# A change to a kernel

A Trainium2 kernel in raw Bass. Each change is traced through the code before it is run; then its result is given, and at the end why.

## The inputs

From the reference program:

~~~python
D_MODEL = 1024
BATCH = 1
SEQ = 256
DEPTH = 2
HEAD_DIM = 64
QBLOCK = 128
ROPE_THETA = 10000.0
PLE_DIM = 256
LN_EPS = 1e-5
RMS_EPS = 1e-6
NEG = -1e30
BIG = 1e30
A_HEADS = 8
IDX_HEADS = 8
IDX_DIM = 64
DSA_TOPK_MAX = 256
B_HEADS = 8
CMP_LEN = 32
CMP_STRIDE = 16
SEL_LEN = 32
SEL_BLOCKS_MAX = 8
WINDOW = 512
C_HEADS = 16
FORGET_BIAS_INIT = 3.0
N_EXPERTS = 64
TOP_K = 8
N_GROUPS = 8
TOPK_GROUPS = 4
D_EXPERT = 256
ROUTED_SCALE = 2.5
EXPERT_BLOCK = 256
N_EVEN = (DEPTH + 1) // 2
N_ODD = DEPTH // 2
ALPHA = (2.0 * DEPTH) ** 0.25
BETA = (8.0 * DEPTH) ** -0.25
MIX_A = A_HEADS * HEAD_DIM
MIX_B = B_HEADS * HEAD_DIM
MIX_EVEN = MIX_A + MIX_B
MIX_ODD = C_HEADS * HEAD_DIM
EVEN_SPLITS = (MIX_A, HEAD_DIM, HEAD_DIM, IDX_HEADS * IDX_DIM, IDX_DIM, IDX_HEADS, MIX_B, 6 * HEAD_DIM, 3 * B_HEADS)
EVEN_COLS = sum(EVEN_SPLITS)
ODD_SPLITS = (MIX_ODD, MIX_ODD, MIX_ODD, C_HEADS)
ODD_COLS = sum(ODD_SPLITS)
kernel_name = 'hybrid_dsa_nsa_fox_moe_trunk'
~~~

The reference program's inputs, by name, type and shape:

~~~text
x: float32 [1, 256, 1024]
p: float32 [2, 1, 256, 256]
ev_w_in: float32 [1, 1024, 2144]
ev_b_gate: float32 [1, 24]
ev_cmp_pos_k: float32 [1, 32, 64]
ev_cmp_w1_k: float32 [1, 2048, 64]
ev_cmp_w2_k: float32 [1, 64, 64]
ev_cmp_pos_v: float32 [1, 32, 64]
ev_cmp_w1_v: float32 [1, 2048, 64]
ev_cmp_w2_v: float32 [1, 64, 64]
ev_w_o: float32 [1, 1024, 1024]
od_w_in: float32 [1, 1024, 3088]
od_b_f: float32 [1, 16]
od_w_o: float32 [1, 1024, 1024]
ln1_g: float32 [2, 1024]
ln1_b: float32 [2, 1024]
ln2_g: float32 [2, 1024]
ln2_b: float32 [2, 1024]
router_w: float32 [2, 1024, 64]
router_bias: float32 [2, 64]
exp_w1: float32 [2, 64, 1024, 256]
exp_w3: float32 [2, 64, 1024, 256]
exp_w2: float32 [2, 64, 256, 1024]
sh_w1: float32 [2, 1024, 256]
sh_w3: float32 [2, 1024, 256]
sh_w2: float32 [2, 256, 1024]
ple_w_gate: float32 [2, 1024, 1024]
ple_w_proj: float32 [2, 256, 1024]
ple_norm_g: float32 [2, 1024]
~~~

## The kernel

This version passes the check below. Parts that the changes do not touch are left out, as marked.

~~~python
from contextlib import ExitStack
import numpy as np
import concourse.bass as bass
from concourse import mybir
ALU = mybir.AluOpType
ACT = mybir.ActivationFunctionType
F32 = mybir.dt.float32
AX_X = mybir.AxisListType.X
P = 128
D = 1024
DC = D // P
SEQ = 256
NT = SEQ // P
# ... lines 14 to 23 left out
FOX_HEADS = 16
# ... lines 25 to 28 left out
N_CMP = (SEQ - CMP_LEN) // CMP_STRIDE + 1
CMP_PAD = 16
NE = 64
TOP_E = 8
N_GROUPS = 8
TOP_GROUPS = 4
FE = 256
ROUTED_SCALE = 2.5
QA, KA, VA, QI, KI, WI, QB, KC, VC, KS, VS, KW, VW, GB = (
# ... lines 38 to 43 stand in the diff
UNROLL = 4
C_ID = 0
C_CAUSAL = C_ID + P
C_TRI = C_CAUSAL + SEQ
C_COS = C_TRI + 2 * SEQ
C_SIN = C_COS + NT * 32
C_CCOS = C_SIN + NT * 32
C_CSIN = C_CCOS + 32
C_CBIAS = C_CSIN + 32
C_CVALID = C_CBIAS + NT * CMP_PAD
# ... lines 54 to 60 stand in the diff
    t = np.zeros((P, C_END), np.float32)
    r = np.arange(P)
    t[:, C_ID:C_ID + P] = np.eye(P)
    t[:, C_CAUSAL + P:C_CAUSAL + SEQ] = np.where(r[None, :] > r[:, None], NEG, 0.0)
    for c in range(NT):
        tok, pos = c * P + r, np.arange(SEQ)
        t[:, C_TRI + c * SEQ:C_TRI + (c + 1) * SEQ] = tok[:, None] <= pos[None, :]
    inv = 1.0 / (10000.0 ** (np.arange(0, HD, 2, dtype=np.float32) / HD))
    ang = np.arange(SEQ, dtype=np.float32)[:, None] * inv.astype(np.float32)[None, :]
    cos, sin = np.cos(ang), np.sin(ang)
    last = np.arange(N_CMP) * CMP_STRIDE + CMP_LEN - 1
    for c in range(NT):
        t[:, C_COS + 32 * c:C_COS + 32 * c + 32] = cos[c * P:(c + 1) * P]
        t[:, C_SIN + 32 * c:C_SIN + 32 * c + 32] = sin[c * P:(c + 1) * P]
        ok = np.zeros((P, CMP_PAD), bool)
        ok[:, :N_CMP] = last[None, :] <= (c * P + r)[:, None]
        t[:, C_CBIAS + CMP_PAD * c:C_CBIAS + CMP_PAD * (c + 1)] = np.where(ok, 0.0, NEG)
        t[:, C_CVALID + CMP_PAD * c:C_CVALID + CMP_PAD * (c + 1)] = ok
    t[:N_CMP, C_CCOS:C_CCOS + 32] = cos[last]
    t[:N_CMP, C_CSIN:C_CSIN + 32] = sin[last]
    for c in range(CMP_PAD):
        t[c, C_REP + c:C_REP + P:CMP_PAD] = 1.0
    for s in range(HEADS):
        t[s * CMP_PAD:(s + 1) * CMP_PAD, C_BD + slot_head(s)] = 1.0
# ... lines 85 to 90 stand in the diff
        def sb(name, *shape):
            return ctx.enter_context(nc.sbuf_tensor(name, [P, *shape], F32))
        sems = {}
        def sem(name):
            if name not in sems:
                sems[name] = ctx.enter_context(nc.semaphore(name))
            return sems[name]
        ps = ctx.enter_context(nc.psum_tensor("ps", [P, 8, 512], F32))
        ring = sb("ring", RING, SLOT)
        const = sb("const", C_END)
        x_tok = sb("x_tok", NT, D)
        xT = sb("xT", DC, SEQ)
        proj = sb("proj", NT, EVEN_COLS)
        qkT = sb("qkT", 17, SEQ)
        roped = sb("roped", NT, 2048)
        pT = sb("pT", 2, 1024)
        o_tok = sb("o_tok", NT, D)
        gb_row = sb("gb_row", 2, D)
        router_w = sb("router_w", DC, NE)
        router_b = sb("router_b", NE)
        p_tok = sb("p_tok", NT, PLE)
        bgate = sb("bgate", 24)
        fox_b = sb("fox_b", FOX_HEADS)
# ... lines 114 to 124 stand in the diff
        small_pT = small[:, 768:1024].rearrange("p (t n) -> p t n", t=NT)
        v_bd = pT[:, 0, 0:512]
        v_fox = proj[:, :, :].rearrange("p t n -> p (t n)")[:, 0:NT * D].rearrange("p (t n) -> p t n", t=NT)
        logf = small[:, 64:64 + NT * FOX_HEADS].rearrange("p (t n) -> p t n", t=NT)
        aug_k = small[:, 256:512]
# ... lines 130 to 138 stand in the diff
        coef_h = rows[:, 32:40]
        mean_var = rows[:, 40:42]
        rstd = rows[:, 42:43]
        ple_ss = rows[:, 43:45]
        best8 = rows[:, 48:56]
        gscore = rows[:, 56:64]
        gmask0 = rows[:, 64:72]
        gmax = rows[:, 72:136].rearrange("p (g e) -> p g e", g=8)
        gate_sig = rows[:, 136:184]
        cmp_m = rows[:, 184:200]
        fox_t = rows[:, 200:232]
        fox_zb = rows[:, 232:264]
        sb_ = rows[:, 264:328]
# ... lines 152 to 158 left out
        ident = const[:, C_ID:C_ID + P]
        block = ctx.enter_context(nc.Block())
        items = []
        def static_item(parts, release):
            items.append((parts, release))
        def piece(w, c0, c1):
            n = c1 - c0
            return ((0, DC * n), (DC, n), w.rearrange("(p c) n -> p c n", c=DC)[:, :, c0:c1])
        proj_pieces = {
            0: [(c, min(c + PIECE, EVEN_COLS)) for c in range(0, EVEN_COLS, PIECE)],
            1: [(3 * D, ODD_COLS)] + [(c, c + PIECE) for c in range(0, 3 * D, PIECE)],
        }
        first_item = {}
        shared_item = {}
        for L in range(DEPTH):
            w_in = a["ev_w_in"][0] if L % 2 == 0 else a["od_w_in"][0]
            w_o = a["ev_w_o"][0] if L % 2 == 0 else a["od_w_o"][0]
            first_item[L] = len(items)
            for n, (c0, c1) in enumerate(proj_pieces[L % 2]):
                static_item([piece(w_in, c0, c1)], ("proj_mm", L, n))
# ... lines 179 to 187 stand in the diff
        def release_value(rel):
            what, L, n = rel
            if what == "proj_mm":
# ... lines 191 to 198 stand in the diff
        for k, (parts, _) in enumerate(items):
# ... lines 200 to 205 stand in the diff
            eng.wait_ge(w_loaded[k % RING], loaded[k])
        UP_N = DC * FE
        DOWN0 = 2 * UP_N
        def ffn_views(slot):
            w1 = ring[:, slot, 0:UP_N].rearrange("p (c f) -> p c f", c=DC)
            w3 = ring[:, slot, UP_N:2 * UP_N].rearrange("p (c f) -> p c f", c=DC)
            w2 = ring[:, slot, DOWN0:DOWN0 + 2 * D].rearrange("p (c n) -> p c n", c=2)
            return w1, w3, w2
        @block.sync
        def _(sp):
            def ffn_load(slot, w1, w3, w2):
                up = "(p c) f -> p (c f)"
# ... lines 218 to 223 stand in the diff
                k = first_item[L]
                e0 = shared_item[L] + 1
                end = e0 + NE + 3
                while k < end:
# ... lines 228 to 237 stand in the diff
                    parts = items[k][0]
                    if parts == "shared":
                        ffn_load(k % RING, a["sh_w1"][L], a["sh_w3"][L], a["sh_w2"][L])
                    elif parts == "expert":
                        e = k - e0
                        ffn_load(k % RING, a["exp_w1"][L, e], a["exp_w3"][L, e], a["exp_w2"][L, e])
                    else:
                        for (lo, hi), (c, n), src in parts:
                            sp.dma_start(slot_view(k, n, c), src).then_inc(w_loaded[k % RING], 16)
                    k += 1
            for t in range(NT):
                sp.wait_ge(sem(f"ple_out{DEPTH - 1}"), t + 1)
                sp.dma_start(out[0, t * P:(t + 1) * P, :], x_tok[:, t, :]).then_inc(sem("out_stored"), 16)
            sp.wait_ge(sem("out_stored"), 16 * NT)
        @block.gpsimd
        def _(pool):
# ... lines 254 to 264 left out
            for L in range(DEPTH):
                if L:
                    pool.wait_ge(sem(f"router_mm{L - 1}"), NT)
                    pool.wait_ge(sem(f"router_dve{L - 1}"), NT)
                    pool.wait_ge(sem(f"pT_tp{L - 1}"), NT)
                pool.dma_start(router_w[:, :, :], a["router_w"][L].rearrange("(p c) n -> p c n", c=DC)).then_inc(sem("layer_loaded"), 16)
# ... lines 271 to 276 stand in the diff
                    pool.dma_start(gb_row[:, 1, :], a[b or g][L].partition_broadcast(P)).then_inc(sem("gb_loaded"), 16)
        UNITS = {0: [("sel", t, g) for t in range(NT) for g in range(2)]
                 + [("win", t, g) for t in range(NT) for g in range(2)]
                 + [("dsa", t, g) for t in range(NT) for g in range(2)],
                 1: [("fox", t, g) for t in range(NT) for g in range(4)]}
        BRANCH = {"sel": (20, 28, VS), "win": (20, 30, VW), "dsa": (0, 8, VA)}
# ... lines 283 to 287 left out
        def _(pe):
# ... lines 289 to 298 left out
            def attention(L):
                units = UNITS[L % 2]
                for u in range(len(units) + 2):
                    if u < len(units):
                        what, t, g = units[u]
# ... lines 304 to 306 left out
                        for s, h in enumerate(unit_slots(g)):
# ... lines 308 to 315 left out
                            else:
                                q0, k0, _ = BRANCH[what]
# ... lines 318 to 320 left out
                    if 1 <= u <= len(units):
                        v = u - 1
                        what, t, g = units[v]
# ... lines 324 to 333 left out
                    if u >= 2:
                        v = u - 2
                        what, t, g = units[v]
# ... lines 337 to 350 left out
            for L in range(DEPTH):
# ... lines 352 to 360 left out
                if L % 2 == 0:
                    for j, (c0, c1) in enumerate(proj_pieces[0]):
# ... lines 363 to 365 left out
                        for t in range(NT):
                            if j >= 2:
                                pe.wait_ge(sem(f"proj_t{t}_{L}"), j - 1)
# ... lines 369 to 372 left out
                    for m in range(4):
                        pe.wait_ge(sem(f"roped{L}"), (1, 3, 4, 5)[m])
# ... lines 375 to 432 left out
                else:
# ... lines 434 to 441 left out
                    for j in range(4):
# ... lines 443 to 445 left out
                        for half in range(2):
                            if j >= 2:
                                pe.wait_ge(sem(f"proj_t{half}_{L}"), j - 1)
# ... lines 449 to 459 left out
                    for j in range(2):
# ... lines 461 to 463 left out
                        for t in range(NT):
                            pe.wait_ge(sem(f"proj_t{t}_{L}"), j + 3)
# ... lines 466 to 480 left out
                for n in range(2):
                    k = shared_item[L] - 2 + n
                    wait_item(pe, k)
                    w = slot_view(k, PIECE, DC)
                    for t in range(NT):
                        for c in range(DC):
                            ins = pe.matmul(ps[:, 4 + 2 * t + n, :], xT[:, c, t * P:(t + 1) * P], w[:, c, :],
                                            start=(c == 0), stop=(c == DC - 1))
                        ins.then_inc(sem(f"wo_mm{L}"), 1)
                transpose_x(3 * L + 1, x_tok, lambda t: pe.wait_ge(sem(f"ln1_out{L}"), t + 1))
                wait_xT(3 * L + 1)
                pe.wait_ge(sem("layer_loaded"), 48 * (L + 1))
                for t in range(NT):
                    for c in range(DC):
                        ins = pe.matmul(ps[:, 4 + t, 0:NE], xT[:, c, t * P:(t + 1) * P], router_w[:, c, :],
# ... lines 496 to 535 stand in the diff
                        ins = pe.transpose(ps[:, 4, c * SEQ + t * P:c * SEQ + (t + 1) * P], p_tok[:, t, c::2], ident)
                    ins.then_inc(sem(f"pT_tp{L}"), 1)
                pe.wait_ge(sem(f"pT_done{L}"), 1)
                wait_item(pe, kp)
                w = slot_view(kp, D, 2)
                for t in range(NT):
                    for half in range(2):
                        for c in range(2):
                            ins = pe.matmul(ps[:, 4 + 2 * t + half, :], ple_pT[:, c, t * P:(t + 1) * P],
                                            w[:, c, half * PIECE:(half + 1) * PIECE], start=(c == 0), stop=(c == 1))
                    ins.then_inc(sem(f"ple_mm{L}"), 1)
                transpose_x(3 * L + 2, x_tok, lambda t: pe.wait_ge(sem(f"ln2_out{L}"), t + 1))
# ... lines 548 to 558 left out
        def _(act):
            def copy_T(name, count):
                for t in range(NT):
                    act.wait_ge(sem("xT_tp"), count + t + 1)
                    act.activation(xT[:, 0:4, t * P:(t + 1) * P],
                                   ps[:, 2 * t, :].rearrange("p (c n) -> p c n", c=4),
                                   ACT.Copy).then_inc(sem(name), 1)
            def attention(L):
                units = UNITS[L % 2]
                for u in range(len(units) + 1):
                    if u < len(units):
                        what, t, g = units[u]
# ... lines 571 to 577 left out
                    if u >= 1:
# ... lines 579 to 584 left out
                        act.activation(pT[:, v % 2, 0:n], ps[:, 4:6, :].rearrange("p b n -> p (b n)")[:, 0:n],
                                       ACT.Copy).then_inc(sem(f"pT_copied{L}"), 1)
            rs_count = [0]
            def rsqrt_guess():
                rs_count[0] += 1
                act.wait_ge(sem("var_ready"), rs_count[0])
                act.activation(rstd, var_eps, ACT.Ln).then_inc(sem("var_ln"), 1)
                act.wait_ge(sem("var_ln"), rs_count[0])
                act.activation(rstd, rstd, ACT.Exp, scale=-0.5).then_inc(sem("rstd_guess"), 1)
            tp = 0
            for L in range(DEPTH):
                copy_T("xT_act", tp)
                tp += NT
                if L % 2 == 0:
# ... lines 599 to 603 left out
                    for need, s, d in dups[0:2]:
                        act.wait_ge(sem(f"roped{L}"), (need + 1 if need == 1 else 3))
                        act.activation(roped[:, :, d * HD:(d + 1) * HD], roped[:, :, s * HD:(s + 1) * HD], ACT.Copy)\
                           .then_inc(sem(f"dup{L}"), 1)
                    for m in range(4):
                        if m == 3:
                            for need, s, d in dups[2:4]:
                                act.wait_ge(sem(f"roped{L}"), 5)
# ... lines 612 to 614 left out
                        act.activation(qkT[:, 4 * m:4 * m + 4, :],
                                       ps[:, 2 * (m % 2):2 * (m % 2) + 2, :].rearrange("p b (c n) -> p (b c) n", c=2),
                                       ACT.Copy).then_inc(sem(f"qkT_copied{L}"), 1)
# ... lines 618 to 626 left out
                    act.activation(small_pT, ps[:, 4, 0:SEQ], ACT.Copy).then_inc(sem("cmp_pT_copied"), 1)
# ... lines 628 to 634 left out
                else:
# ... lines 636 to 645 left out
                    for j in range(2):
                        act.wait_ge(sem(f"proj_mm{L}"), NT + 8 + 2 * j + 1)
                        act.activation(v_fox[:, 0, j * PIECE:(j + 1) * PIECE], ps[:, 2 * j, :], ACT.Copy)\
# ... lines 649 to 651 left out
                tp += NT
                rsqrt_guess()
                rsqrt_guess()
                copy_T("xT_act", tp)
                tp += NT
# ... lines 657 to 675 stand in the diff
                rsqrt_guess()
                for t in range(NT):
                    act.wait_ge(sem(f"ple_mm{L}"), t + 1)
                    act.activation(roped[:, t, 0:D], ps[:, 4 + 2 * t:6 + 2 * t, :], ACT.Square,
# ... lines 680 to 690 left out
        def _(dve):
            step = [0]
            rs_count = [0]
            chain = sem("dve_step")
            def seq(ins):
                step[0] += 1
                ins.then_inc(chain, 1)
                dve.wait_ge(chain, step[0])
# ... lines 699 to 713 left out
            def attention(L):
                units = UNITS[L % 2]
                for u in range(len(units) + 2):
                    if u < len(units):
                        what, t, g = units[u]
# ... lines 719 to 734 left out
                    if u >= 2 and u % 2 == 1:
                        v = u - 2
                        what, t, g = units[v]
# ... lines 738 to 764 left out
            def rsqrt(v, scale, eps):
                rs_count[0] += 1
                dve.tensor_scalar(var_eps, v, scale, eps, ALU.mult, ALU.add).then_inc(sem("var_ready"), 1)
# ... lines 768 to 771 left out
            def layer_norm(L, which, other):
                j = 3 * L + which - 1
                for t in range(NT):
                    for half in range(2):
                        xs = x_tok[:, t, half * PIECE:(half + 1) * PIECE]
                        if which == 1:
                            dve.wait_ge(sem(f"wo_mm{L}"), NT * half + t + 1)
# ... lines 779 to 790 left out
            for L in range(DEPTH):
                copy_T("xT_dve", tp)
                tp += NT
                if L % 2 == 0:
# ... lines 795 to 800 left out
                    for groups in (((QA, 8, 0),), ((KA, 1, 8),), ((QI, 9, 10),), ((QB, 8, 20),), ((KS, 1, 28), (KW, 1, 30))):
                        for src, n, dst in groups:
                            for t in range(NT):
# ... lines 804 to 807 left out
                                if t == NT - 1 and (src, n, dst) == groups[-1]:
                                    ins.then_inc(sem(f"roped{L}"), 1)
                                else:
                                    seq(ins)
                        dve.wait_ge(sem(f"roped{L}"), 1) if groups[0][0] == QA else None
                    dve.wait_ge(sem(f"roped{L}"), 5)
# ... lines 814 to 833 left out
                    dve.tensor_tensor(gate_sig.rearrange("p (t n) -> p t n", t=NT), proj[:, :, GB:GB + 24],
                                      bgate[:, :].unsqueeze(1).to_broadcast([P, NT, 24]), ALU.add).then_inc(sem("gate_z"), 1)
# ... lines 836 to 856 left out
                    for t in range(NT):
                        sc = cmp_s[:, t, :].rearrange("p (s c) -> p s c", s=8)
                        dve.tensor_tensor(sc, sc, const[:, C_CVALID + t * CMP_PAD:C_CVALID + (t + 1) * CMP_PAD]
                                          .unsqueeze(1).to_broadcast([P, 8, CMP_PAD]), ALU.mult).then_inc(sem("cmp_p"), 1)
# ... lines 861 to 864 left out
                    for t in range(NT):
# ... lines 866 to 870 left out
                        dve.tensor_tensor(o_tok[:, t, 512:1024].rearrange("p (h d) -> p h d", h=8),
                                          ps[:, 6 + t, :].rearrange("p (h d) -> p h d", h=8),
                                          coef_h.unsqueeze(2).to_broadcast([P, 8, HD]), ALU.mult).then_inc(sem("cmp_out"), 1)
# ... lines 874 to 896 left out
                else:
# ... lines 898 to 906 left out
                    dve.tensor_tensor(logf.rearrange("p t n -> p (t n)"), z, fox_t, ALU.subtract).then_inc(sem("logf"), 1)
# ... lines 908 to 931 left out
                for t in range(NT):
                    s = sig[:, t, :]
                    dve.wait_ge(sem("router_e"), NT * L + t + 1)
# ... lines 935 to 940 left out
                    seq(dve.tensor_tensor(gscore, gmax[:, :, 0], gmax[:, :, 1], ALU.add))
# ... lines 942 to 944 left out
                    seq(dve.tensor_scalar(gscore, gscore, TAKEN, 1.0, ALU.is_equal, ALU.subtract))
                    gm = gscore.unsqueeze(2).to_broadcast([P, 8, 8])
                    seq(dve.tensor_scalar(gmask0, gscore, 1.0, None, ALU.add))
                    g0 = gmask0.unsqueeze(2).to_broadcast([P, 8, 8])
                    sb3 = sb_.rearrange("p (g e) -> p g e", g=8)
                    seq(dve.tensor_tensor(sb3, sb3, g0, ALU.mult))
                    seq(dve.scalar_tensor_tensor(sb3, gm, -NEG, sb3, ALU.mult, ALU.add))
# ... lines 952 to 993 stand in the diff
                for t in range(NT):
                    dve.wait_ge(sem(f"ple_sq{L}"), t + 1)
                    rsqrt(ple_ss[:, t:t + 1], 1.0 / D, RMS_EPS)
                    dve.wait_ge(sem("gb_loaded"), 32 * (3 * L + 3))
                    seq(dve.scalar_tensor_tensor(y_acc[:, t, :], ps[:, 4 + 2 * t:6 + 2 * t, :].rearrange("p b n -> p (b n)"),
                                                 rstd, gb_row[:, 0, :], ALU.mult, ALU.mult))
                    dve.engine_nop().then_inc(sem("gb_used"), 1)
                for t in range(NT):
                    dve.wait_ge(sem(f"ple_sig{L}"), t + 1)
                    seq(dve.tensor_tensor(y_acc[:, t, :], y_acc[:, t, :], roped[:, t, 0:D], ALU.mult))
                    seq(dve.tensor_tensor(x_tok[:, t, :], x_tok[:, t, :], y_acc[:, t, :], ALU.add))
# ... lines 1005 to 1024 left out
~~~

## The check

Each version is built for the chip and then run in the instruction-level simulator with its race detector on. The run must end, and the outputs must be finite and agree with the reference within bounds. A version can fail by a data race, a semaphore race, a deadlock, NaN or inf, wrong values, a read of memory that it has not written, or a refusal by the build. The simulator fills memory that was never written with NaN and refuses most reads of bytes that still belong to an earlier tile.

## Change 1, to the kernel above

~~~diff
--- before.py
+++ after.py
@@ -38,6 +38,9 @@
     0, 512, 576, 640, 1152, 1216, 1224, 1736, 1800, 1864, 1928, 1992, 2056, 2120)
 EVEN_COLS = 2144
 ODD_COLS = 3 * D + FOX_HEADS
+SLOTS = 64
+PAIRS = NE // 2
+LAG = 4
 RING = 4
 SLOT = 6144
 PIECE = 512
@@ -54,7 +57,8 @@
 C_REP = C_CVALID + NT * CMP_PAD
 C_BD = C_REP + P
 C_DELTA = C_BD + HEADS
-C_END = C_DELTA + FOX_HEADS // 2
+C_IOTA = C_DELTA + FOX_HEADS // 2
+C_END = C_IOTA + SLOTS
 def slot_head(s):
     return 2 * (s % 4) + s // 4
 def constant_table():
@@ -85,6 +89,7 @@
     for h in range(FOX_HEADS):
         t[64 * (h % 2) + h, C_DELTA + h // 2] = 1.0
         t[64 * (h % 2) + 32 + h, C_DELTA + h // 2] = -1.0
+    t[:, C_IOTA:C_IOTA + SLOTS] = np.arange(SLOTS)
     return t
 def build_trunk(nc, a, out):
     with ExitStack() as ctx:
@@ -114,11 +119,13 @@
         small = sb("small", 1024)
         stats = sb("stats", NT, 2, 6)
         selbias = sb("selbias", NT, SEQ)
-        gates = sb("gates", NT, 1 + NE)
+        gates = sb("gates", NT, NE)
+        rows = sb("rows", 512)
+        over_int = ctx.enter_context(nc.sbuf_tensor("over_int", [P, 1], mybir.dt.int32))[:, :]
         scores = roped[:, :, :].rearrange("p t n -> p (t n)").rearrange("p (u n) -> p u n", u=4)
         cmp_w1 = o_tok[:, :, :].rearrange("p t n -> p (t n)").rearrange("p (l f) -> p l f", l=CMP_LEN)
-        h_silu = roped[:, 0, 0:1024].rearrange("p (b n) -> p b n", b=2)
-        h_gated = roped[:, 1, 0:1024].rearrange("p (b n) -> p b n", b=2)
+        h_silu_all = roped[:, 0, 0:512]
+        h_all = roped[:, 0, 512:1024]
         y_acc = o_tok
         cmp_blk = selbias[:, :, :].rearrange("p t n -> p (t n)")[:, 0:CMP_LEN * N_CMP].rearrange("p (l c) -> p l c", l=CMP_LEN)
         cmp_s = small[:, 512:768].rearrange("p (t n) -> p t n", t=NT)
@@ -130,9 +137,21 @@
         proj_flat = proj[:, :, :].rearrange("p t n -> p (t n)")
         aug_q = proj_flat[:, NT * D:NT * D + 8 * SEQ].rearrange("p (h n) -> p h n", h=8)
         aug_d = small[:, 512:768]
+        yT = proj_flat[:, 0:1024].rearrange("p (c n) -> p c n", c=DC)
+        y_pair = proj_flat[:, 1024:2048]
+        xe = proj_flat[:, 2048:3072].rearrange("p (b c n) -> p b c n", b=2, c=DC)
+        sel = proj_flat[:, 3072:3584].rearrange("p (b t n) -> p b t n", b=2, t=NT)
+        selg = proj_flat[:, 3584:3840].rearrange("p (t n) -> p t n", t=NT)
+        selT = roped[:, 0, 1024:1536].rearrange("p (b n) -> p b n", b=2)
+        h_silu = roped[:, 0, 1536:1792].rearrange("p (b n) -> p b n", b=2)
+        h_exp = roped[:, 0, 1792:2048].rearrange("p (b n) -> p b n", b=2)
+        chosen = roped[:, 1, 0:128].rearrange("p (t n) -> p t n", t=NT)
+        place = roped[:, 1, 128:256].rearrange("p (t n) -> p t n", t=NT)
+        gates_over = roped[:, 1, 256:384].rearrange("p (t n) -> p t n", t=NT)
+        over_row = rows[:, 490:491]
+        over_all = rows[:, 491:492]
         ple_pT = pT[:, 0, 0:512].rearrange("p (c n) -> p c n", c=2)
         relu_buf = pT[:, 1, 0:512].rearrange("p (b n) -> p b n", b=2)
-        rows = sb("rows", 512)
         neg_max = rows[:, 0:8].rearrange("p (u s) -> p u s", u=2)
         denom = rows[:, 8:24].rearrange("p (u s) -> p u s", u=2)
         coef = rows[:, 24:32]
@@ -179,9 +198,9 @@
             for n in range(2):
                 static_item([piece(w_o, n * PIECE, (n + 1) * PIECE)], ("wo_mm", L, n))
             shared_item[L] = len(items)
-            items.append(("shared", ("moe_down", L, 0)))
+            items.append(("shared", ("shared_down", L, 0)))
             for e in range(NE):
-                items.append(("expert", ("moe_down", L, e + 1)))
+                items.append(("expert", ("exp_down", L, e)))
             static_item([((0, 2 * D), (2, D), a["ple_w_proj"][L].rearrange("(p c) n -> p c n", c=2))], ("ple_mm", L, 0))
             for n in range(2):
                 static_item([piece(a["ple_w_gate"][L], n * PIECE, (n + 1) * PIECE)], ("ple_mm", L, 1 + n))
@@ -191,8 +210,10 @@
                 return sem(f"proj_mm{L}"), NT * (n + 1)
             if what == "wo_mm":
                 return sem(f"wo_mm{L}"), NT * (n + 1)
-            if what == "moe_down":
-                return sem("moe_down"), L * (NE + 1) + n + 1
+            if what == "shared_down":
+                return sem("shared_down"), L + 1
+            if what == "exp_down":
+                return sem("exp_down"), L * NE + n + 1
             return sem(f"ple_mm{L}"), NT * (n + 1)
         loaded = []
         total = [0] * RING
@@ -200,6 +221,8 @@
             total[k % RING] += 16 * (3 if parts in ("shared", "expert") else len(parts))
             loaded.append(total[k % RING])
         w_loaded = [sem(f"w_loaded{s}") for s in range(RING)]
+        def pair_of(e):
+            return e // 2
         def slot_view(k, n, c):
             return ring[:, k % RING, 0:c * n].rearrange("p (c n) -> p c n", c=c)
         def wait_item(eng, k):
@@ -218,6 +241,12 @@
                 sp.dma_start(ring[:, slot, 0:UP_N], w1.rearrange(up, c=DC)).then_inc(w_loaded[slot], 16)
                 sp.dma_start(ring[:, slot, UP_N:2 * UP_N], w3.rearrange(up, c=DC)).then_inc(w_loaded[slot], 16)
                 sp.dma_start(ring[:, slot, DOWN0:DOWN0 + 2 * D], w2.rearrange(up, c=2)).then_inc(w_loaded[slot], 16)
+            def over_load(L, e):
+                up = "(p c) f -> p (c f)"
+                done = sem(f"over_loaded{L}")
+                sp.dma_start(ring[:, 0, 0:UP_N], a["exp_w1"][L, e].rearrange(up, c=DC)).then_inc(done, 16)
+                sp.dma_start(ring[:, 0, UP_N:2 * UP_N], a["exp_w3"][L, e].rearrange(up, c=DC)).then_inc(done, 16)
+                sp.dma_start(ring[:, 0, DOWN0:DOWN0 + 2 * D], a["exp_w2"][L, e].rearrange(up, c=2)).then_inc(done, 16)
             sp.dma_start(x_tok[:, :, :], a["x"][0].rearrange("(t p) n -> p t n", p=P)).then_inc(sem("x_loaded"), 16)
             sp.dma_start(const[:, :], a["const"]).then_inc(sem("const_loaded"), 16)
             for L in range(DEPTH):
@@ -228,10 +257,19 @@
                     if k == e0 + UNROLL:
                         with sp.Fori(1, NE // UNROLL) as i:
                             for u in range(UNROLL):
-                                sp.wait_ge(sem("moe_down"), i * UNROLL + (L * (NE + 1) + 2 + u - RING))
+                                sp.wait_ge(sem("exp_down"), i * UNROLL + (L * NE + 1 + u - RING))
                                 e = i * UNROLL + u
                                 ffn_load((e0 + u) % RING, a["exp_w1"][L, e], a["exp_w3"][L, e], a["exp_w2"][L, e])
                         k = e0 + NE
+                        sp.wait_ge(sem("over_flag"), L + 1)
+                        flag = sp.value_load(over_int[0:1, 0:1], min_val=0, max_val=1)
+                        with sp.If(flag > 0):
+                            sp.wait_ge(sem("exp_down"), (L + 1) * NE)
+                            over_load(L, 0)
+                            with sp.Fori(1, NE) as e:
+                                sp.wait_ge(sem(f"over_added{L}"), e)
+                                over_load(L, e)
+                            sp.wait_ge(sem(f"over_added{L}"), NE)
                         continue
                     if k >= RING:
                         sp.wait_ge(*release_value(items[k - RING][1]))
@@ -271,6 +309,9 @@
                 pool.dma_start(router_b[:, :], a["router_bias"][L].partition_broadcast(P)).then_inc(sem("layer_loaded"), 16)
                 pool.dma_start(p_tok[:, :, :], a["p"][L, 0].rearrange("(t p) n -> p t n", p=P)).then_inc(sem("layer_loaded"), 16)
                 for n, (g, b) in enumerate((("ln1_g", "ln1_b"), ("ln2_g", "ln2_b"), ("ple_norm_g", None))):
+                    if n == 1:
+                        pool.wait_ge(sem("place_max"), L + 1)
+                        pool.partition_all_reduce(over_all, over_row, P, bass.bass_isa.ReduceOp.max).then_inc(sem("place_all"), 1)
                     if 3 * L + n:
                         pool.wait_ge(sem("gb_used"), NT * (3 * L + n))
                     pool.dma_start(gb_row[:, 0, :], a[g][L].partition_broadcast(P)).then_inc(sem("gb_loaded"), 16)
@@ -496,40 +537,130 @@
                                         start=(c == 0), stop=(c == DC - 1))
                     ins.then_inc(sem(f"router_mm{L}"), 1)
                 pe.wait_ge(sem(f"router_dve{L}"), NT)
-                base = L * (NE + 1)
-                def up(n, par, slot):
+                ks = shared_item[L]
+                def up_all(slot):
                     w1, w3, _ = ffn_views(slot)
                     for b, w in enumerate((w1, w3)):
                         for f in range(2):
                             for c in range(DC):
-                                ins = pe.matmul(ps[:, 4 + 2 * par + b, f * SEQ:(f + 1) * SEQ], w[:, c, f::2],
+                                ins = pe.matmul(ps[:, 4 + b, f * SEQ:(f + 1) * SEQ], w[:, c, f::2],
                                                 xT[:, c, :], start=(c == 0), stop=(c == DC - 1))
-                    ins.then_inc(sem("moe_up"), 1)
-                def down(n, par, slot):
+                    return ins
+                def down_all(slot):
                     _, _, w2 = ffn_views(slot)
-                    pe.wait_ge(sem("moe_h"), n + 1)
-                    if base or not isinstance(n, int) or n >= 1:
-                        pe.wait_ge(sem("moe_added"), n)
                     for t in range(NT):
                         for half in range(2):
                             for f in range(2):
-                                ins = pe.matmul(ps[:, 2 * t + half, :], h_gated[:, par, f * SEQ + t * P:f * SEQ + (t + 1) * P],
+                                ins = pe.matmul(ps[:, 2 * t + half, :], h_all[:, f * SEQ + t * P:f * SEQ + (t + 1) * P],
                                                 w2[:, f, half * PIECE:(half + 1) * PIECE], start=(f == 0), stop=(f == 1))
-                    ins.then_inc(sem("moe_down"), 1)
-                ks = shared_item[L]
+                    return ins
                 wait_item(pe, ks)
-                up(base, 0, ks % RING)
-                with pe.Fori(0, NE // UNROLL) as i:
-                    for u in range(UNROLL):
+                pe.wait_ge(sem("router_e"), NT * (L + 1))
+                up_all(ks % RING).then_inc(sem("shared_up"), 1)
+                pe.wait_ge(sem(f"router_dve{L}"), NT)
+                for t in range(NT):
+                    for c in range(t + 1):
+                        ins = pe.matmul(ps[:, 6 + t, 0:NE], const[:, C_TRI + c * SEQ + t * P:C_TRI + c * SEQ + (t + 1) * P],
+                                        chosen[:, c, :], start=(c == 0), stop=(c == t))
+                ins.then_inc(sem("place_mm"), 1)
+                pe.wait_ge(sem("shared_h"), L + 1)
+                down_all(ks % RING).then_inc(sem("shared_down"), 1)
+                E0, M0 = L * NE, L * PAIRS
+                def gather(e, par, pair_par):
+                    pe.wait_ge(sem("sel_built"), pair_of(e) + (M0 + 1))
+                    pe.wait_ge(sem("xe_copied"), e + E0) if not (L == 0 and isinstance(e, int) and e == 0) else None
+                    for c in range(DC):
+                        for t in range(NT):
+                            ins = pe.matmul(ps[:, 0, c * SLOTS:(c + 1) * SLOTS], x_tok[:, t, c::DC],
+                                            sel[:, pair_par, t, par * SLOTS:(par + 1) * SLOTS], start=(t == 0), stop=(t == NT - 1))
+                    ins.then_inc(sem("gathered"), 1)
+                def exp_up(e, par, slot):
+                    w1, w3, _ = ffn_views(slot)
+                    pe.wait_ge(sem("xe_copied"), e + (E0 + 1))
+                    if not (L == 0 and isinstance(e, int) and e == 0):
+                        pe.wait_ge(sem("exp_h"), e + E0)
+                    for b, w in enumerate((w1, w3)):
+                        for f in range(2):
+                            for c in range(DC):
+                                ins = pe.matmul(ps[:, 1 + b, f * SLOTS:(f + 1) * SLOTS], w[:, c, f::2],
+                                                xe[:, par, c, :], start=(c == 0), stop=(c == DC - 1))
+                    ins.then_inc(sem("exp_up"), 1)
+                def exp_down(e, par, slot, first):
+                    _, _, w2 = ffn_views(slot)
+                    pe.wait_ge(sem("exp_h"), e + (E0 + 1))
+                    if not (L == 0 and first):
+                        pe.wait_ge(sem("y_copied"), e + E0)
+                    if par == 1:
+                        pe.wait_ge(sem("selT_copied"), pair_of(e) + (M0 + 1))
+                    for c in range(DC):
+                        for f in range(2):
+                            ins = pe.matmul(ps[:, 3, c * SLOTS:(c + 1) * SLOTS], w2[:, f, c * P:(c + 1) * P],
+                                            h_exp[:, par, f * SLOTS:(f + 1) * SLOTS], start=(f == 0), stop=(f == 1))
+                    ins.then_inc(sem("exp_down"), 1)
+                def sel_transpose(m):
+                    pe.wait_ge(sem("selg_built"), m + (M0 + 1))
+                    pe.wait_ge(sem("y_copied"), 2 * m + (E0 + 1))
+                    for t in range(NT):
+                        ins = pe.transpose(ps[:, 3, t * P:(t + 1) * P], selg[:, t, :], ident)
+                    ins.then_inc(sem("selT_tp"), 1)
+                def y_transpose(m, first):
+                    pe.wait_ge(sem("y_copied"), 2 * m + (E0 + 2))
+                    if not (L == 0 and first):
+                        pe.wait_ge(sem("yp_copied"), m + M0)
+                    for c in range(DC):
+                        ins = pe.transpose(ps[:, 4 + c // 4, (c % 4) * P:(c % 4 + 1) * P], yT[:, c, :], ident)
+                    ins.then_inc(sem("y_tp"), 1)
+                def scatter(m, t, pair_par, first):
+                    if t == 0:
+                        pe.wait_ge(sem("yp_copied"), m + (M0 + 1))
+                        pe.wait_ge(sem("selT_copied"), m + (M0 + 1))
+                    if not (L == 0 and first and t == 0):
+                        pe.wait_ge(sem("y_added"), 2 * m + (2 * M0 + t))
+                    for half in range(2):
+                        ins = pe.matmul(ps[:, 6 + half, :], selT[:, pair_par, t * P:(t + 1) * P],
+                                        y_pair[:, half * PIECE:(half + 1) * PIECE], start=True, stop=True)
+                    ins.then_inc(sem("scattered"), 1)
+                def pe_step(i, u):
+                    e = i * UNROLL + u
+                    m = i * (UNROLL // 2) + u // 2
+                    const_i = isinstance(i, int)
+                    if not const_i or e < NE:
                         slot = (ks + 1 + u) % RING
                         pe.wait_ge(w_loaded[slot], i * 48 + loaded[ks + 1 + u])
-                        if u % 2 == 0 and base == 0:
-                            pe.wait_ge(sem("moe_h"), i * UNROLL + (base + u))
-                        else:
-                            pe.wait_ge(sem("moe_h"), i * UNROLL + (base + u))
-                        up(None, (u + 1) % 2, slot)
-                        down(i * UNROLL + (base + u), u % 2, (ks + u) % RING)
-                down(base + NE, NE % 2, (ks + NE) % RING)
+                        exp_up(e, u % 2, slot)
+                    if u % 2 == 0 and (not const_i or 1 <= m <= PAIRS):
+                        sel_transpose(m - 1)
+                    if u % 2 == 1 and (not const_i or 1 <= m <= PAIRS):
+                        y_transpose(m - 1, const_i and m == 1)
+                    if not const_i or e + 1 < NE:
+                        gather(e + 1, (u + 1) % 2, ((u + 1) // 2) % 2)
+                    if not const_i or 1 <= e <= NE:
+                        exp_down(e - 1, (u + 1) % 2, (ks + u) % RING, const_i and e == 1)
+                    if u % 2 == 0 and (not const_i or 2 <= m <= PAIRS + 1):
+                        scatter(m - 2, 1, (u // 2) % 2, const_i and m == 2)
+                    if u % 2 == 1 and (not const_i or 1 <= m <= PAIRS):
+                        scatter(m - 1, 0, (u // 2 + 1) % 2, const_i and m == 1)
+                pe.wait_ge(sem("shared_added"), L + 1)
+                gather(0, 0, 0)
+                for u in range(UNROLL):
+                    pe_step(0, u)
+                with pe.Fori(1, NE // UNROLL - 1) as i:
+                    for u in range(UNROLL):
+                        pe_step(i, u)
+                for u in range(UNROLL):
+                    pe_step(NE // UNROLL - 1, u)
+                for u in range(LAG - 1):
+                    pe_step(NE // UNROLL, u)
+                pe.wait_ge(sem("y_added"), 2 * (M0 + PAIRS))
+                pe.wait_ge(sem("over_flag"), L + 1)
+                flag = pe.value_load(over_int[0:1, 0:1], min_val=0, max_val=1)
+                with pe.If(flag > 0):
+                    with pe.Fori(0, NE) as e:
+                        pe.wait_ge(sem(f"over_loaded{L}"), 48 * e + 48)
+                        up_all(0).then_inc(sem(f"over_up{L}"), 1)
+                        pe.wait_ge(sem(f"over_h{L}"), e + 1)
+                        down_all(0).then_inc(sem(f"over_down{L}"), 1)
+                    pe.wait_ge(sem(f"over_added{L}"), NE)
                 kp = ks + 1 + NE
                 for t in range(NT):
                     for c in range(2):
@@ -657,19 +788,68 @@
                 for t in range(NT):
                     act.wait_ge(sem(f"router_mm{L}"), t + 1)
                     act.activation(sig[:, t, :], ps[:, 4 + t, 0:NE], ACT.Exp, scale=-1.0).then_inc(sem("router_e"), 1)
-                base = L * (NE + 1)
-                def silu(n, par, first=False):
-                    act.wait_ge(sem("moe_up"), n + 1)
-                    if not first:
-                        act.wait_ge(sem("moe_h"), n - 1)
-                    act.activation(h_silu[:, par, :], ps[:, 4 + 2 * par, :], ACT.Silu).then_inc(sem("moe_silu"), 1)
-                silu(base, 0, first=True)
-                silu(base + 1, 1, first=(base == 0))
-                with act.Fori(0, NE // UNROLL - 1) as i:
+                act.wait_ge(sem("shared_up"), L + 1)
+                act.activation(h_silu_all, ps[:, 4, :], ACT.Silu).then_inc(sem("shared_silu"), 1)
+                E0, M0 = L * NE, L * PAIRS
+                def xe_copy(e, par):
+                    act.wait_ge(sem("gathered"), e + (E0 + 1))
+                    if E0 or not isinstance(e, int) or e >= 2:
+                        act.wait_ge(sem("exp_up"), e + (E0 - 1))
+                    act.activation(xe[:, par, :, :], ps[:, 0, :].rearrange("p (c n) -> p c n", c=DC), ACT.Copy)\
+                       .then_inc(sem("xe_copied"), 1)
+                def silu(e, par):
+                    act.wait_ge(sem("exp_up"), e + (E0 + 1))
+                    if E0 or not isinstance(e, int) or e >= 2:
+                        act.wait_ge(sem("exp_h"), e + (E0 - 1))
+                    act.activation(h_silu[:, par, :], ps[:, 1, 0:2 * SLOTS], ACT.Silu).then_inc(sem("exp_silu"), 1)
+                def y_copy(e, par):
+                    act.wait_ge(sem("exp_down"), e + (E0 + 1))
+                    if par == 0 and (M0 or not isinstance(e, int) or e >= 2):
+                        act.wait_ge(sem("y_tp"), pair_of(e) + M0)
+                    act.activation(yT[:, :, par * SLOTS:(par + 1) * SLOTS],
+                                   ps[:, 3, :].rearrange("p (c n) -> p c n", c=DC), ACT.Copy).then_inc(sem("y_copied"), 1)
+                def selT_copy(m, pair_par):
+                    act.wait_ge(sem("selT_tp"), m + (M0 + 1))
+                    if M0 or not isinstance(m, int) or m >= 2:
+                        act.wait_ge(sem("scattered"), 2 * m + (2 * M0 - 2))
+                    act.activation(selT[:, pair_par, :], ps[:, 3, 0:SEQ], ACT.Copy).then_inc(sem("selT_copied"), 1)
+                def yp_copy(m):
+                    act.wait_ge(sem("y_tp"), m + (M0 + 1))
+                    if M0 or not isinstance(m, int) or m >= 1:
+                        act.wait_ge(sem("scattered"), 2 * m + 2 * M0)
+                    act.activation(y_pair, ps[:, 4:6, :], ACT.Copy).then_inc(sem("yp_copied"), 1)
+                def act_step(i, u):
+                    e = i * UNROLL + u
+                    m = i * (UNROLL // 2) + u // 2
+                    const_i = isinstance(i, int)
+                    if u % 2 == 0 and (not const_i or 1 <= m <= PAIRS):
+                        pass
+                    if not const_i or e < NE:
+                        silu(e, u % 2)
+                    if u % 2 == 0 and (not const_i or 1 <= m <= PAIRS):
+                        selT_copy(m - 1, (u // 2 + 1) % 2)
+                    if u % 2 == 1 and (not const_i or 1 <= m <= PAIRS):
+                        yp_copy(m - 1)
+                    if not const_i or e + 1 < NE:
+                        xe_copy(e + 1, (u + 1) % 2)
+                    if not const_i or 1 <= e <= NE:
+                        y_copy(e - 1, (u + 1) % 2)
+                xe_copy(0, 0)
+                for u in range(UNROLL):
+                    act_step(0, u)
+                with act.Fori(1, NE // UNROLL - 1) as i:
                     for u in range(UNROLL):
-                        silu(i * UNROLL + (base + 2 + u), u % 2)
-                for u in range(UNROLL - 1):
-                    silu(base + NE - 2 + u, u % 2)
+                        act_step(i, u)
+                for u in range(UNROLL):
+                    act_step(NE // UNROLL - 1, u)
+                for u in range(LAG - 1):
+                    act_step(NE // UNROLL, u)
+                act.wait_ge(sem("over_flag"), L + 1)
+                flag = act.value_load(over_int[0:1, 0:1], min_val=0, max_val=1)
+                with act.If(flag > 0):
+                    with act.Fori(0, NE) as e:
+                        act.wait_ge(sem(f"over_up{L}"), e + 1)
+                        act.activation(h_silu_all, ps[:, 4, :], ACT.Silu).then_inc(sem(f"over_silu{L}"), 1)
                 act.wait_ge(sem(f"pT_tp{L}"), NT)
                 act.activation(ple_pT, ps[:, 4, :], ACT.Copy).then_inc(sem(f"pT_done{L}"), 1)
                 rsqrt_guess()
@@ -952,42 +1132,100 @@
                     seq(dve.max(best8, sb_))
                     seq(dve.match_replace(sb_, best8, sb_, TAKEN))
                     seq(dve.tensor_scalar(sb_, sb_, TAKEN, None, ALU.is_equal))
-                    g1 = gates[:, t, 1:1 + NE]
+                    g1 = gates[:, t, :]
+                    seq(dve.tensor_copy(chosen[:, t, :], sb_))
                     seq(dve.tensor_tensor(g1, s, sb_, ALU.mult))
                     seq(dve.tensor_reduce(rstd, g1, AX_X, ALU.add))
                     seq(dve.reciprocal(rstd, rstd))
-                    seq(dve.tensor_scalar(g1, g1, rstd, ROUTED_SCALE, ALU.mult, ALU.mult))
-                    seq(dve.memset(gates[:, t, 0:1], 1.0))
-                    dve.memset(y_acc[:, t, :], 0.0).then_inc(sem(f"router_dve{L}"), 1)
-                dve.wait_ge(sem(f"router_dve{L}"), NT)
-                base = L * (NE + 1)
-                def gate_h(n, par, first=False):
-                    dve.wait_ge(sem("moe_silu"), n + 1)
-                    if not first:
-                        dve.wait_ge(sem("moe_down"), n - 1)
-                    dve.tensor_tensor(h_gated[:, par, :], h_silu[:, par, :], ps[:, 5 + 2 * par, :], ALU.mult)\
-                       .then_inc(sem("moe_h"), 1)
-                def add_y(n, col):
-                    dve.wait_ge(sem("moe_down"), n + 1)
-                    if not isinstance(n, int) or n >= 1:
-                        dve.wait_ge(sem("moe_added"), n)
-                    for t in range(NT):
-                        ins = dve.scalar_tensor_tensor(y_acc[:, t, :], ps[:, 2 * t:2 * t + 2, :].rearrange("p b n -> p (b n)"), gates[:, t, col],
-                                                       y_acc[:, t, :], ALU.mult, ALU.add)
-                    ins.then_inc(sem("moe_added"), 1)
-                gate_h(base, 0, first=True)
-                gate_h(base + 1, 1, first=(base == 0))
-                with dve.Fori(0, NE // UNROLL - 1) as i:
+                    dve.tensor_scalar(g1, g1, rstd, ROUTED_SCALE, ALU.mult, ALU.mult).then_inc(sem(f"router_dve{L}"), 1)
+                    dve.wait_ge(sem(f"router_dve{L}"), t + 1)
+                dve.wait_ge(sem("place_mm"), L + 1)
+                for t in range(NT):
+                    ins = dve.tensor_tensor(place[:, t, :], ps[:, 6 + t, 0:NE], chosen[:, t, :], ALU.mult)
+                seq(ins)
+                seq(dve.tensor_scalar(place, place, 1.0, None, ALU.subtract))
+                dve.tensor_reduce(over_row, place, mybir.AxisListType.XY, ALU.max).then_inc(sem("place_max"), 1)
+                seq(dve.scalar_tensor_tensor(gates_over, place, float(SLOTS), gates[:, :, :], ALU.is_ge, ALU.mult))
+                dve.wait_ge(sem("shared_silu"), L + 1)
+                dve.tensor_tensor(h_all, h_silu_all, ps[:, 5, :], ALU.mult).then_inc(sem("shared_h"), 1)
+                E0, M0 = L * NE, L * PAIRS
+                def sel_build(m, pair_par):
+                    if M0 or not isinstance(m, int) or m >= 2:
+                        dve.wait_ge(sem("gathered"), 2 * m + (E0 - 2))
+                        dve.wait_ge(sem("selg_built"), m + (M0 - 1))
+                    cols = slice(0, 2) if isinstance(m, int) and m == 0 else (slice(2 * m, 2 * m + 2) if isinstance(m, int) else bass.ds(2 * m, 2))
+                    for t in range(NT):
+                        ins = dve.tensor_tensor(sel[:, pair_par, t, :].rearrange("p (e s) -> p e s", e=2),
+                                                place[:, t, cols].unsqueeze(2).to_broadcast([P, 2, SLOTS]),
+                                                const[:, C_IOTA:C_IOTA + SLOTS].unsqueeze(1).to_broadcast([P, 2, SLOTS]),
+                                                ALU.is_equal)
+                    ins.then_inc(sem("sel_built"), 1)
+                def selg_build(m, pair_par):
+                    dve.wait_ge(sem("sel_built"), m + (M0 + 1))
+                    if M0 or not isinstance(m, int) or m >= 1:
+                        dve.wait_ge(sem("selT_tp"), m + M0)
+                    cols = slice(2 * m, 2 * m + 2) if isinstance(m, int) else bass.ds(2 * m, 2)
+                    for t in range(NT):
+                        ins = dve.tensor_tensor(selg[:, t, :].rearrange("p (e s) -> p e s", e=2),
+                                                sel[:, pair_par, t, :].rearrange("p (e s) -> p e s", e=2),
+                                                gates[:, t, cols].unsqueeze(2).to_broadcast([P, 2, SLOTS]), ALU.mult)
+                    ins.then_inc(sem("selg_built"), 1)
+                def gate_h(e, par):
+                    dve.wait_ge(sem("exp_silu"), e + (E0 + 1))
+                    if E0 or not isinstance(e, int) or e >= 2:
+                        dve.wait_ge(sem("exp_down"), e + (E0 - 1))
+                    dve.tensor_tensor(h_exp[:, par, :], h_silu[:, par, :], ps[:, 2, 0:2 * SLOTS], ALU.mult)\
+                       .then_inc(sem("exp_h"), 1)
+                def add_y(m, t):
+                    dve.wait_ge(sem("scattered"), 2 * m + (2 * M0 + t + 1))
+                    if M0 or not isinstance(m, int) or m >= 1:
+                        dve.wait_ge(sem("y_added"), 2 * m + (2 * M0 + t - 1))
+                    dve.tensor_tensor(y_acc[:, t, :], ps[:, 6:8, :].rearrange("p b n -> p (b n)"), y_acc[:, t, :], ALU.add)\
+                       .then_inc(sem("y_added"), 1)
+                def dve_step(i, u):
+                    e = i * UNROLL + u
+                    m = i * (UNROLL // 2) + u // 2
+                    const_i = isinstance(i, int)
+                    if not const_i or e < NE:
+                        gate_h(e, u % 2)
+                    if u % 2 == 1 and (not const_i or m < PAIRS):
+                        selg_build(m, (u // 2) % 2)
+                    if u % 2 == 1 and (not const_i or m + 2 < PAIRS):
+                        sel_build(m + 2, (u // 2) % 2)
+                    if u % 2 == 0 and (not const_i or 2 <= m <= PAIRS + 1):
+                        add_y(m - 2, 1)
+                    if u % 2 == 1 and (not const_i or 1 <= m <= PAIRS):
+                        add_y(m - 1, 0)
+                sel_build(0, 0)
+                sel_build(1, 1)
+                dve.wait_ge(sem("place_all"), L + 1)
+                dve.tensor_scalar(over_int, over_all, float(SLOTS), None, ALU.is_ge).then_inc(sem("over_flag"), 1)
+                dve.wait_ge(sem("shared_down"), L + 1)
+                for t in range(NT):
+                    ins = dve.tensor_copy(y_acc[:, t, :], ps[:, 2 * t:2 * t + 2, :].rearrange("p b n -> p (b n)"))
+                ins.then_inc(sem("shared_added"), 1)
+                dve.wait_ge(sem("shared_added"), L + 1)
+                for u in range(UNROLL):
+                    dve_step(0, u)
+                with dve.Fori(1, NE // UNROLL - 1) as i:
                     for u in range(UNROLL):
-                        add_y(i * UNROLL + (base + u), bass.ds(i * UNROLL + u, 1))
-                        gate_h(i * UNROLL + (base + 2 + u), u % 2)
-                for u in range(UNROLL - 1):
-                    n = NE - UNROLL + u
-                    add_y(base + n, slice(n, n + 1))
-                    gate_h(base + n + 2, u % 2)
-                for n in (NE - 1, NE):
-                    add_y(base + n, slice(n, n + 1))
-                dve.wait_ge(sem("moe_added"), base + NE + 1)
+                        dve_step(i, u)
+                for u in range(UNROLL):
+                    dve_step(NE // UNROLL - 1, u)
+                for u in range(LAG - 1):
+                    dve_step(NE // UNROLL, u)
+                dve.wait_ge(sem("y_added"), 2 * (M0 + PAIRS))
+                flag = dve.value_load(over_int[0:1, 0:1], min_val=0, max_val=1)
+                with dve.If(flag > 0):
+                    with dve.Fori(0, NE) as e:
+                        dve.wait_ge(sem(f"over_silu{L}"), e + 1)
+                        dve.tensor_tensor(h_all, h_silu_all, ps[:, 5, :], ALU.mult).then_inc(sem(f"over_h{L}"), 1)
+                        dve.wait_ge(sem(f"over_down{L}"), e + 1)
+                        for t in range(NT):
+                            ins = dve.scalar_tensor_tensor(y_acc[:, t, :], ps[:, 2 * t:2 * t + 2, :].rearrange("p b n -> p (b n)"),
+                                                           gates_over[:, t, bass.ds(e, 1)], y_acc[:, t, :], ALU.mult, ALU.add)
+                        ins.then_inc(sem(f"over_added{L}"), 1)
+                    dve.wait_ge(sem(f"over_added{L}"), NE)
                 layer_norm(L, 2, lambda t, half: y_acc[:, t, half * PIECE:(half + 1) * PIECE])
                 copy_T("xT_dve", tp)
                 tp += NT
~~~

### Trace

1. Hunks in order.
- Constants: `SLOTS = 64`, `PAIRS = 32`, `LAG = 4`. `C_IOTA` adds 64 columns to `const`.
- Buffers: `gates` loses a column, `rows` moves up, `over_int` is new. New views are cut from `proj_flat`, `roped` and `rows`.
- Items: `moe_down` splits into `shared_down` and `exp_down`.
- SP: the expert loop waits on `exp_down`; an `If` overflow path is added.
- Pool: `partition_all_reduce` sits between `place_max` and `place_all`.
- PE: shared expert on banks 4,5 then 0-3; place in 6,7; gather 0; up 1,2; down and selT 3; y transpose 4,5; scatter 6,7.
- ACT and DVE: matching copy, silu, build, gate and add steps.

2. Space. In floats, for the buffers printed: ring 24576, const 1360 (with `HEADS` 8), x_tok 2048, xT 2048, proj 4288, qkT 4352, roped 4096, pT 2048, o_tok 2048, gb_row 2048, router_w 512, router_b 64, p_tok 512, bgate 24, fox_b 16, small 1024, stats 24, selbias 512, gates 128, rows 512. Their sum is 52240, or 208960 bytes, plus 4 for `over_int`. The Trainium skill's SBUF page gives about 208 KiB usable, 212992 bytes. These fit with about 4 KB to spare, before any buffer in left-out lines.

3. Overlap of views. In `proj_flat` (4288): yT 0-1024, y_pair to 2048, xe to 3072, sel 2*2*128 to 3584, selg to 3840. In `roped[:, 0]`: h_silu_all 0-512, h_all to 1024, selT to 1536, h_silu to 1792, h_exp to 2048. In `roped[:, 1]`: chosen, place and gates_over end at 384. All are disjoint. The other `rows` views near 490 are in left-out lines, so that overlap cannot be tested.

4. Place. `chosen` is copied from `sb_` before `router_dve`; PE waits `router_dve >= NT`. With lhsT = TRI[c], columns t, the product is an inclusive count. For t=0 only c=0 is used, for t=1 both. `place` is count*chosen-1, so unchosen gives -1 and matches no iota value; chosen ranks start at 0. Rank 64 and above goes to `gates_over`. The values are consistent, and each dependent DVE step is inside `seq` or has a later wait.

5. Shared expert. Could `up_all` overwrite router logits in banks 4,5? PE waits `router_e >= NT*(L+1)`, after ACT read them. DVE reads bank 5 for `shared_h`; PE waits that before `down_all`. DVE copies banks 0-3, then `shared_added`, which PE awaits before `gather(0)`. Closed. Place banks 6,7 are read by DVE before `shared_h`, so a later scatter is also safe.

6. Pool ordering. At n=0 LN1 gains are loaded; at n=1 Pool waits `place_max`, which needs LN1, the router and PE's place matmuls, none of them behind this `place_all`. DVE waits `place_all` before `over_flag` and behind its own `place_max`, while PE and ACT wait for Pool there only through DVE. No cycle.

7. SP ring. Trip i=1, u=0, L=0: wait is 4+1-4=1, expert 0's down; e=4 goes to slot (e0)%4. i=15, u=3: 60+4-4=60, expert 59; e=63. Item e0+3 waits `shared_down >= L+1`. PE waits `i * 48 + loaded[ks + 1 + u]`, three DMAs of 16 per item. Consistent.

8. First trips, L=0. PE: gather(0), exp_up(0), gather(1) after `xe_copied >= 1`, then exp_up(1) after `xe_copied >= 2` and `exp_h >= 1`, gather(2), exp_down(0). ACT: xe_copy(0), silu(0), xe_copy(1), silu(1), xe_copy(2), y_copy(0). DVE: gate_h(0), gate_h(1), selg_build(0), sel_build(2), which waits `gathered >= 2`. Each producer is earlier in its queue. No cycle.

9. Bank 3, step e=2m. Does sel_transpose(m-1) overwrite y? It waits `y_copied >= 2m-1`, the copy of expert 2m-2, the last down issued. exp_down(2m-1) has par 1 and waits `selT_copied >= m`. exp_down(2m) waits `y_copied >= 2m`. Each write follows the last reader. Closed.

10. Banks 0, 1, 2. gather(e) waits `xe_copied >= e`. exp_up(e) waits `exp_h >= e`, and gate_h follows silu, so both banks are free. Closed.

11. Banks 4-7. y_transpose(m-1) at step 2m+1 waits `y_copied >= 2m`, and `yp_copied >= m-1`. scatter(m,0) waits `y_added >= 2m`, scatter(m,1) `y_added >= 2m+1`. With m=5, L=0 these are 10 and 11, the counts after add_y(4,1) and add_y(5,0). Closed.

12. SBUF reuse. xe: xe_copy(e) waits `exp_up >= e-1`, so exp_up(e-2) is done. h_silu: `exp_h >= e-1`. h_exp: `exp_down >= e-1`. selT: `scattered >= 2m-2`, so pair m-2 is finished. y_pair: `scattered >= 2m`. yT: even copy of pair p waits `y_tp >= p`; the odd copy follows it on ACT's queue, which the Trainium skill calls strict FIFO. sel: sel_build(m+2) waits `gathered >= 2m+2` and `selg_built >= m+1`. selg: `selT_tp >= m`. All hold.

13. Slot parity. selT_copy(m-1) at u=0 uses index 1; m is even, so m-1 is odd. scatter(m-1, 0) uses the same formula; scatter(m-2,1) uses m's parity. They agree.

14. Tail. i=16: u=0 gives sel_transpose(31), exp_down(63), scatter(30,1); u=1 y_transpose(31), scatter(31,0); u=2 scatter(31,1). ACT gives selT_copy(31), y_copy(63), yp_copy(31). DVE gives add_y(30,1), add_y(31,0), add_y(31,1). Final `y_added` is 64 = 2*PAIRS. Layer 1 starts its waits at 64 and 32, all reached.

15. Layout. gather uses `x_tok[:, t, c::DC]`, matching the (p c) weight order. up uses `f::2`, matching w2's (p c). exp_down gives d=c*128+p, and y_transpose places it in column c*128 of banks 4,5. Products have shapes 128x64, 128x128, 128x512, within one bank each. Empty slots give zeros.

16. Overflow. DVE calls `value_load` without waiting `over_flag` itself. Is `over_int` written? DVE first waits `y_added`, whose increments come from DVE instructions behind the write; the FIFO closes it. The others wait `over_flag`. If taken: SP loads slot 0 only after all `exp_down`, then after `over_added >= e`; PE waits 48e+48; h_all is rewritten only after `over_down`. Sound both ways. `over_int` is rewritten in layer 1 after all layer 0 readers, through ple work.

17. Legality. Pool touches SBUF only. `place[:, t, cols]` with i=14, u=3 reaches m=31, columns 62-63, in bounds. Each DVE operation has at most one PSUM input. Expressions such as `e // 2` on a loop register, and the arguments of `partition_all_reduce`, cannot be settled from the printed lines.

18. Weighing: the riskiest access is bank 3, shared by exp_down and sel_transpose; `pe.wait_ge(sem("selT_copied"), pair_of(e) + (M0 + 1))` with the `y_copied` waits closes it. No fault is found. The remaining risk is a build refusal of a new construct or an overlap in unseen `rows` views. A pass is forecast.

Verdict before the run: it passes the check (chance of passing: 77 in 100).

### Result

The version passed the check.

## Why change 1 passed

A near version failed with a data race:

~~~text
PsumBankConflict: PSUM bank conflict (core 0): PE WRITE(ps) and the earlier DVE READ(ps) both use PSUM bank 6, partitions 0-31, and nothing orders them: the earlier instruction is DVE instruction #586 and engine PE is only synchronized with DVE instructions through #585.
Prior Instruction I-5653 : DVE TensorTensor wait:S[y_added]>=62 out=[dt.float32@o_tok_set+1024:[[2048, 128], [1, 1024]]] in=[dt.float32@ps_set+3072:[[4096, 128], [1, 1024]], dt.float32@o_tok_set+1024:[[2048, 128], [1, 1024]]] op=AluOpType.add  update:S[y_added]++1
[cut]
~~~

From that version to this one:

~~~diff
--- before.py
+++ after.py
@@ -652,8 +652,8 @@
                 for u in range(LAG - 1):
                     pe_step(NE // UNROLL, u)
+                pe.wait_ge(sem("y_added"), 2 * (M0 + PAIRS))
                 pe.wait_ge(sem("over_flag"), L + 1)
                 flag = pe.value_load(over_int[0:1, 0:1], min_val=0, max_val=1)
                 with pe.If(flag > 0):
-                    pe.wait_ge(sem("y_added"), 2 * (M0 + PAIRS))
                     with pe.Fori(0, NE) as e:
                         pe.wait_ge(sem(f"over_loaded{L}"), 48 * e + 48)
~~~

The weakest place is the handover of PSUM banks 6 and 7 from the expert loop to the PLE matmuls. `add_y(31, 1)` reads `ps[:, 6:8, :]`; soon afterwards PE writes `ps[:, 4 + 2 * t + half, :]`, which for t=1 is banks 6 and 7. The line that orders them is `pe.wait_ge(sem("y_added"), 2 * (M0 + PAIRS))`, placed before `pe.If`. In layer 0 it waits for 64, the count after the last add.

The near version had that wait only inside `with pe.If(flag > 0)`. With the flag at 0 it is skipped. PE's last count is then 63, from `scatter(m - 2, 1, ...)` with m=33. The message fits: its DVE instruction #586 waits `S[y_added]>=62`, which is `add_y(31, 1)`, and PE knows only #585, which is `add_y(31, 0)`. The PE writer is likely the first PLE matmul of t=1, as the message does not name it. `pT_done` and the weight load do not stand behind that add, and `ln2_out` is awaited only after the PLE matmuls.

The rule is in the message: nothing may leave two engines unordered on one bank and 32-partition quadrant. The Trainium skill's PSUM page agrees, per bank and 32-partition quadrant. Had the branch been taken, its wait would have held (not run).

On a chip. No chip run of this version is shown, and a pass in the simulator leaves that open.

The trace in hindsight. The forecast was right. Step 14 came closest: it counted the final `y_added` as 64 but never asked whether PE waits for it before the PLE matmuls reuse banks 6 and 7. Step 11 covered only reuse inside the loop, and step 18 named bank 3 as the riskiest access. The result settles the builder doubts of step 17, `e // 2` on a loop register and `partition_all_reduce`, and shows no failure from the `rows` overlap left open in step 3. Step 16 rests on the `y_added` wait and queue order for `over_int`; whether the overflow branch ran in layer 1 is not shown.

To carry over. When a pipelined loop is followed by an optional branch, check that the wait for the last reader of each PSUM bank lies on the path that skips the branch, against the next code that writes that bank.
